# A change to a kernel

A Trainium2 kernel in Tile for eight cores. Each change is traced through the code before it is run; then its result is given, and at the end why.

## The inputs

From the reference program:

~~~python
D_MODEL = 1024
BATCH = 1
SEQ = 512
DEPTH = 2
GRID_W = 64
CTX_LEN = 256
RET_HEADS = 4
RET_DIM = 64
RET_W = RET_HEADS * RET_DIM
RET_CHUNK = 128
MLA_HEADS = 8
MLA_NOPE = 64
MLA_ROPE = 32
MLA_V = 64
MLA_Q_RANK = 256
MLA_KV_RANK = 128
MLA_W = MLA_HEADS * MLA_V
POOL_GROUPS = 4
POOL_WINDOWS = (2, 4, 8, 16)
POOL_W = D_MODEL - RET_W - MLA_W
POOL_GDIM = POOL_W // POOL_GROUPS
MIX_W = RET_W + MLA_W + POOL_W
IN_SIZES = (RET_W, RET_W, RET_W, RET_W, MLA_Q_RANK, MLA_KV_RANK, MLA_ROPE, POOL_W)
IN_W = sum(IN_SIZES)
D_FF = 4 * D_MODEL
Q_BLOCK = 128
ROPE_BASE = 10000.0
EPS = 1e-6
kernel_name = "hybrid_retention_mla_pool_dit"
_drawn_inputs = setup_float32
def setup_float32(seed: int = 0) -> dict:
    key = jax.random.key(0)
    ks = jax.random.split(key, 20)
    f32 = jnp.float32
    def nrm(k, shape, fan_in):
        return jax.random.normal(k, shape, f32) * (fan_in ** -0.5)
    def gain(k, shape):
        return 1.0 + 0.02 * jax.random.normal(k, shape, f32)
    base = 1.0 - 2.0 ** (-5.0 - jnp.arange(RET_HEADS, dtype=f32))
    logit = jnp.log(base) - jnp.log1p(-base)
    ret_decay_logit = jnp.broadcast_to(logit, (DEPTH, 2, RET_HEADS)) + 0.1 * jax.random.normal(ks[12], (DEPTH, 2, RET_HEADS), f32)
    return {
        "x": jax.random.normal(ks[0], (BATCH, SEQ, D_MODEL), f32),
        "c": jax.random.normal(ks[1], (BATCH, D_MODEL), f32),
        "ctx": jax.random.normal(ks[2], (BATCH, CTX_LEN, D_MODEL), f32),
        "c_ctx": jax.random.normal(ks[3], (D_MODEL,), f32),
        "w_ada": nrm(ks[4], (DEPTH, D_MODEL, 6 * D_MODEL), D_MODEL),
        "b_ada": 0.01 * jax.random.normal(ks[5], (DEPTH, 6 * D_MODEL), f32),
        "norm_mix": gain(ks[6], (DEPTH, D_MODEL)),
        "w_in": nrm(ks[7], (DEPTH, D_MODEL, IN_W), D_MODEL),
        "q_norm": gain(ks[8], (DEPTH, MLA_Q_RANK)),
        "w_uq": nrm(ks[9], (DEPTH, MLA_Q_RANK, MLA_HEADS * (MLA_NOPE + MLA_ROPE)), MLA_Q_RANK),
        "kv_norm": gain(ks[10], (DEPTH, MLA_KV_RANK)),
        "w_ukv": nrm(ks[11], (DEPTH, MLA_KV_RANK, MLA_HEADS * (MLA_NOPE + MLA_V)), MLA_KV_RANK),
        "ret_decay_logit": ret_decay_logit,
        "w_pool": nrm(ks[13], (DEPTH, POOL_GROUPS, POOL_GDIM, POOL_GDIM), POOL_GDIM),
        "pool_scale": 1.0 + 0.1 * jax.random.normal(ks[14], (DEPTH, POOL_W), f32),
        "w_out": nrm(ks[15], (DEPTH, MIX_W, D_MODEL), MIX_W),
        "norm_mlp": gain(ks[16], (DEPTH, D_MODEL)),
        "w_ff1": nrm(ks[17], (DEPTH, D_MODEL, D_FF), D_MODEL),
        "w_ff2": nrm(ks[18], (DEPTH, D_FF, D_MODEL), D_FF),
        "norm_final": gain(ks[19], (D_MODEL,)),
    }
def setup_float32(seed=0):
    import zlib
    import numpy as np
    out = dict(_drawn_inputs(seed))
    spreads = {}
    factors = {'norm_mix': 4.255, 'q_norm': 8.0, 'kv_norm': 8.0, 'norm_mlp': 2.839, 'norm_final': 2.899}
    for name, (base, spread) in spreads.items():
        noise = np.random.default_rng([zlib.crc32(name.encode()), seed]).standard_normal(out[name].shape)
        drawn = base * np.exp(spread * noise) if base else spread * noise
        out[name] = __import__('jax').numpy.asarray(drawn.astype(out[name].dtype))
    for name, factor in factors.items():
        out[name] = (out[name] * factor).astype(out[name].dtype)
    return out
def setup_inputs():
    return {k: jnp.asarray(v).astype(jnp.bfloat16) for k, v in setup_float32(0).items()}
~~~

## The kernel

This version passes the check below. Parts that the changes do not touch are left out, as marked.

~~~python
from contextlib import ExitStack
import numpy as np
import concourse.bass as bass
from concourse import mybir
from concourse.masks import make_identity
BF = mybir.dt.bfloat16
F32 = mybir.dt.float32
H16 = mybir.dt.float16
A = mybir.AluOpType
AF = mybir.ActivationFunctionType
X = mybir.AxisListType.X
EPS = 1e-6
# ... lines 13 to 31 left out
def _tables():
# ... lines 33 to 36 left out
    qk = np.concatenate([np.concatenate([c / 8, c], 0), np.concatenate([s / 8, s], 0)], 1)
# ... lines 38 to 43 left out
    perm = np.zeros((128, 128))
# ... lines 45 to 50 left out
        for length, n, off in ((512, 256, 0), (256, 128, 1024)):
# ... lines 52 to 64 left out
def kernel(tc, ins, outs):
    nc = tc.nc
    t_fin, t_qk, t_q, t_kpe, t_perm, t_band = _tables()
    d_qk = nc.inline_tensor(t_qk, name="tab_qk")
    d_q = nc.inline_tensor(t_q, name="tab_q")
    d_kpe = nc.inline_tensor(t_kpe, name="tab_kpe")
    d_perm = nc.inline_tensor(t_perm, name="tab_perm")
# ... lines 72 to 79 left out
    sb = es.enter_context(tc.sbuf_pool(name="sb", bufs=1))
    psa = es.enter_context(tc.psum_pool(name="psa", bufs=2))
    psb = es.enter_context(tc.psum_pool(name="psb", bufs=4))
    V, S, T, G, SP = nc.vector, nc.scalar, nc.tensor, nc.gpsimd, nc.sync
    sync_dep = mybir.DependencyInfo(mybir.DependencyClass.Sync, mybir.DependencyReason.DATA)
    pid = nc.partition_id()
    hf = pid // 4
    hd = pid % 4
    def after(i, *deps):
        for d in deps:
            tc.add_manual_dep(i.ins, d.ins.name, sync_dep, reason="pace")
        return i
    def pA():
        return psa.tile([128, 1024], F32, name="pA", tag="A")
    def pB():
        return psb.tile([128, 512], F32, name="pB", tag="B")
    def st(shape, dt, name, l=""):
        return sb.tile(shape, dt, name=f"{name}{l}", tag=name)
# ... lines 98 to 102 left out
    xt = sb.tile([96, 1024], BF, name="xt")
    wAg = sb.tile([128, 8, 256], BF, name="wAg")
    wAc = sb.tile([128, 8, 416], BF, name="wAc")
    wB = sb.tile([128, 8, 256], BF, name="wB")
# ... lines 107 to 111 left out
    tabqk = sb.tile([128, 1024], H16, name="tabqk")
    tabq = sb.tile([128, 512], H16, name="tabq")
    tabk = sb.tile([128, 64], H16, name="tabk")
    perm = sb.tile([128, 128], H16, name="perm")
# ... lines 116 to 118 left out
    pscale = sb.tile([128, 2], BF, name="pscale")
# ... lines 120 to 123 left out
        return SP.dma_start(out=wAc[:, k0:k1], in_=win(l)[:, k0:k1, 1024:1440])
    def load_wag(l):
        return SP.dma_start(out=wAg[:], in_=win(l)[:, :, 768:1024])
    def load_wb(l, c, src):
        return SP.dma_start(out=wB[:, :, c:c + 64], in_=win(l)[:, :, bass.ds(hd * 64 + src, 64)])
    def load_small(l):
        src = ins["w_uq"][l].rearrange("(k p) n -> p k n", p=128)
        a = SP.dma_start(out=wuq[:, :, 0:96], in_=src[:, :, bass.ds(pid * 96, 96)])
        b = SP.dma_start(out=wukv[:], in_=ins["w_ukv"][l, :, bass.ds(pid * 128, 128)])
        return a, b
    def load_wout(l, i):
        src = ins["w_out"][l]
        if i < 2:
            return SP.dma_start(out=wout[0:64, 4 * i:4 * i + 4, :], in_=src[256 + 256 * i:512 + 256 * i, :].rearrange("(r p) n -> p r n", p=64))
        off = hf * 768 if i == 2 else 768 - hf * 768
        return SP.dma_start(out=wout[64:128, 4 * i - 8:4 * i - 4, :], in_=src[bass.ds(off, 256), :].rearrange("(r p) n -> p r n", p=64))
    def load_w1(l, k0, k1):
        return SP.dma_start(out=w1[:, k0:k1, :], in_=ins["w_ff1"][l].rearrange("(k p) n -> p k n", p=128)[:, k0:k1, :])
    def load_w2(l, k0, k1):
        return SP.dma_start(out=w2[:, k0:k1, :], in_=ins["w_ff2"][l].rearrange("(k p) n -> p k n", p=128)[:, k0:k1, :])
    def load_ada(l, j0, j1):
        return SP.dma_start(out=ada[:, j0 * 1024:j1 * 1024], in_=ins["w_ada"][l, :, j0 * 1024:j1 * 1024])
    SP.dma_start(out=crow[0:1, :], in_=ins["c"][:, :])
    SP.dma_start(out=crow[1:2, :], in_=ins["c_ctx"][:].unsqueeze(0))
    load_ada(0, 0, 2)
    S.dma_start(out=xt[0:64, :], in_=ins["x"][0])
    S.dma_start(out=xt[64:96, :], in_=ins["ctx"][0])
    S.preload_act_table_set("natural_log_exp_and_others")
    SP.dma_start(out=hbase[:], in_=d_base[bass.ds(pid, 1)].rearrange("o p n -> (o p) n"))
    S.dma_start(out=dec[:], in_=ins["ret_decay_logit"][:, :, :].rearrange("l d h -> (l d h)").unsqueeze(0))
    SP.dma_start(out=rows1[0:96, :], in_=ins["b_ada"][:, :].rearrange("l (r p) -> (l r) p", p=128))
    SP.dma_start(out=rows1[96:112, :], in_=ins["norm_mix"][:, :].rearrange("l (r p) -> (l r) p", p=128))
    load_wac(0, 0, 4)
    SP.dma_start(out=rows1[112:128, :], in_=ins["norm_mlp"][:, :].rearrange("l (r p) -> (l r) p", p=128))
    SP.dma_start(out=rows2[0:8, :], in_=ins["norm_final"][:].rearrange("(r p) -> r p", p=128))
    SP.dma_start(out=rows2[8:12, :], in_=ins["q_norm"][:, :].rearrange("l (r p) -> (l r) p", p=128))
    SP.dma_start(out=rows2[12:14, :], in_=ins["kv_norm"][:, :])
# ... lines 161 to 164 left out
    ones = {}
    for n in (1024, 256, 128, 64):
        ones[n] = sb.tile([128, 128], BF, name=f"ones{n}")
# ... lines 168 to 171 left out
    vv = sb.tile([128, 6, 128], H16, name="vv")
    hL = sb.tile([128, 8, 512], H16, name="hL")
# ... lines 174 to 177 left out
    mixr = [sb.tile([128, 8, t], H16, name=f"mixr{t}") for t in (96, 64)]
    LATP = ((0, 3), (3, 6), (6, 8))
    CTXP = ((0, 4), (4, 8))
    ffrL = [sb.tile([128, 8, (b - a) * 64], H16, name=f"ffrL{a}") for a, b in LATP]
    ffrC = [sb.tile([128, 8, (b - a) * 32], H16, name=f"ffrC{a}") for a, b in CTXP]
    modg = [sb.tile([128, 8, n], F32, name=f"modg{i}") for i, n in enumerate((32, 64, 96))]
# ... lines 184 to 197 left out
    def send(dst, src, repeat=None, rearrange=None, sync=None, sizes=None):
        s = sems.pop(0)
        inc = cc.remote_dma_broadcast_einops(dst, src, remote_sem=s, repeat=repeat, rearrange=rearrange, sizes=sizes)
        trig = cc.last_trigger
        cc.wait_inc(s, inc, acquire=[dst if sync is None else sync])
        return trig
# ... lines 204 to 210 left out
    nfin = cT[:, 128:136]
# ... lines 212 to 219 left out
    def mods_send(j0, j1, dst):
        p = pB()
        n = (j1 - j0) * 16
        for m in range(j0 * 8, j1 * 8):
            o = (m - j0 * 8) * 2
            T.matmul(p[:, o:o + 2], lhsT=ada[:, m * 128:(m + 1) * 128], rhs=scb[:], start=True, stop=True)
        ms = st([128, n], F32, f"ms{n}")
        ms_inst.append(V.tensor_copy(ms[:], p[:, 0:n]))
        return send(dst[:], ms[:], repeat="R p f -> S p R f")
# ... lines 229 to 240 left out
    TT = (64, 32)
    C0 = (0, 64)
    x = [sb.tile([128, 8, n], F32, name=f"x{n}") for n in TT]
    xg = [sb.tile([128, 8, n], F32, name=f"xg{n}") for n in TT]
    sq = [sb.tile([128, 8, n], BF, name=f"sq{n}") for n in TT]
    h = [sb.tile([128, 8, n], H16, name=f"h{n}") for n in TT]
    def build_lg():
        pd = pB()
        T.matmul(pd[:, 0:16], lhsT=one_row[:], rhs=dec[:], start=True, stop=True)
        V.tensor_copy(dsel[:].unsqueeze(2), pd[:, 0:16].rearrange("p (a h) -> p a h", h=4)[:, :, bass.ds(hd, 1)])
        S.activation(dab[:], dsel[:], AF.Abs)
        S.activation(dab[:], dab[:], AF.Exp, scale=-1.0)
        S.activation(dab[:], dab[:], AF.Ln, bias=1.0)
    def build_lg2():
        V.scalar_tensor_tensor(lg[:], dsel[:], 0.0, dab[:], A.min, A.subtract)
        V.tensor_scalar(nlg[:], lg[:], -1.0, None, A.mult)
        V.tensor_scalar(lgb[:], lg[:], hbase[:, 0:1], None, A.mult)
        lgb1 = lgb[:].rearrange("p (l d) -> p l d", d=2)[:, :, 1]
        V.tensor_scalar(lgb1, lgb1, -1.0, None, A.mult)
# ... lines 260 to 263 left out
    lgb = sb.tile([128, 4], F32, name="lgb")
    dpos = sb.tile([128, 1280], H16, name="dpos")
    def build_pos(op, dst):
        for lo, hi, c in ((0, 1024, 0), (1024, 1280, 1)):
            V.tensor_scalar(dst[:, lo:hi], io[:, lo:hi], hbase[:, c:c + 1], 0.0, A.add, op)
    D = [sb.tile([128, 1792], H16, name="D")] * 2
    E1 = sb.tile([128, 1280], H16, name="E1")
    E2 = sb.tile([128, 1280], H16, name="E2")
    E3 = sb.tile([128, 1024], H16, name="E3")
    def decay_exp_a(l):
        n = 1280 if l == 0 else 1024
        S.activation(E1[:, 0:n], dpos[:, 0:n], AF.Exp, scale=lg[:, 2 * l:2 * l + 1])
        S.activation(E2[:, 0:n], io[:, 0:n], AF.Exp, scale=nlg[:, 2 * l + 1:2 * l + 2])
# ... lines 277 to 287 stand in the diff
    for g in range(2):
        S.copy(x[g][:], px[:, :, C0[g]:C0[g] + TT[g]])
    for g in range(2):
# ... lines 291 to 296 stand in the diff
        for k in range(8):
            T.matmul(pn[:, C0[g]:C0[g] + TT[g]], lhsT=ones[1024][:], rhs=sq[g][:, k, :], start=k == 0, stop=k == 7)
    r0 = st([128, 96], F32, "rn")
    S.activation(r0[:], pn[:, 0:96], AF.Ln, bias=eps[:])
    S.activation(r0[:], r0[:], AF.Exp, scale=-0.5)
    T.transpose(pt[:, 0:128], rows1[:], ident[:])
    T.transpose(pt[:, 128:142], rows2[:], ident[0:14, 0:14])
    S.copy(cT[:, 0:142], pt[:, 0:142])
# ... lines 305 to 318 stand in the diff
        S.activation(r[:], pn[:, o:o + TT[g]], AF.Ln, bias=eps[:])
        S.activation(r[:], r[:], AF.Exp, scale=-0.5)
        return r
    def norm_apply(r, g, k0, k1, shift):
        shp = [128, k1 - k0, TT[g]]
        V.tensor_tensor(xg[g][:, k0:k1], xg[g][:, k0:k1], r[:].unsqueeze(1).to_broadcast(shp), A.mult)
        V.tensor_tensor(h[g][:, k0:k1], xg[g][:, k0:k1], shift[:, k0:k1, g:g + 1].to_broadcast(shp), A.add)
        dst = (hL, hC)[g]
        return send_tok(dst[:, k0:k1], h[g][:, k0:k1])
    silug = sb.tile([128, 4, 96], H16, name="silug")
    def prep_weights(l):
        wk2 = st([128, 8, 64], BF, "wk2", l)
        V.tensor_copy(wk2[:, :, 0:32], wAc[:, :, 384:416])
        V.tensor_copy(wk2[:, :, 32:48], wAc[:, :, 400:416])
        V.tensor_copy(wk2[:, :, 48:64], wAc[:, :, 384:400])
        return wk2
    def prep_uq():
        V.tensor_copy(wuq[:, :, 96:112], wuq[:, :, 80:96])
        V.tensor_copy(wuq[:, :, 112:128], wuq[:, :, 64:80])
    def prep_v(l):
        wvm = st([128, 8], F32, "wvm", l)
        V.tensor_reduce(wvm[:], wB[:, :, 128:192], axis=X, op=A.add)
        V.tensor_scalar(wvm[:], wvm[:], 1.0 / 64.0, None, A.mult)
        wvu = st([128, 8, 128], H16, "wvu", l)
        V.tensor_tensor(wvu[:, :, 0:64], wB[:, :, 128:192], wvm[:].unsqueeze(2).to_broadcast([128, 8, 64]), A.subtract)
        G.tensor_copy(wvu[:, :, 64:128], wB[:, :, 192:256])
        return wvu
    kt_inst = []
    def own_stage(l, g, wk2):
        n = TT[g]
        ms = (2,) if l == 1 and g == 1 else (2, 0, 1)
        pc = pB()
# ... lines 351 to 366 left out
        if g == 0:
            kt = st([128, 64], F32, "kt", l)
            kt_inst.append(V.tensor_tensor(kt[64:128, :], pk[0:64, 0:64], tabk[64:128, :], A.mult))
            V.tensor_tensor(kpx[64:96, :], kt[64:96, :], kt[96:128, :], A.add)
        else:
            V.tensor_copy(kpx[64:96, :], pk[0:32, 0:n])
        rc = st([128, 2, n], F32, f"rc{n}", l)
        q0 = 0 if m0 == 0 else 1
        S.activation(rc[:, q0:2], p2[:, 0:128].rearrange("p (m t) -> p m t", t=64)[:, q0:2, 0:n], AF.Ln, bias=eps[:])
        S.activation(rc[:, q0:2], rc[:, q0:2], AF.Exp, scale=-0.5)
        cn = st([128, 3, n], H16, f"cn{n}", l)
        for m in ms:
            gcol = 136 + 2 * l + m if m < 2 else 140 + l
            V.scalar_tensor_tensor(cn[:, m], pcv[:, m], cT[:, gcol:gcol + 1], rc[:, m // 2], A.mult, A.mult)
        dst = (cL, cC)[g]
        send_tok(dst[:, m0:3], cn[:, m0:3])
        kd = kf[64:96, 0:512] if g == 0 else kf[64:96, 512:768]
        return send(kd.rearrange("p (r t) -> p r t", r=8), kpx[64:96, :], repeat="R p f -> S p R f", sync=kd)
    def gate_stage(l):
        pg = pB()
        for i in range(2):
            for g in range(2 - l):
                for k in range(8):
                    T.matmul(pg[:, i * 128 + C0[g]:i * 128 + C0[g] + TT[g]], lhsT=wAg[:, k, i * 128:i * 128 + 128], rhs=h[g][:, k, :], start=k == 0, stop=k == 7)
        Tq = 96 if l == 0 else 64
        pgv = pg[:, 0:256].rearrange("p (i t) -> p i t", t=128)[:, :, 0:Tq]
        sg_ = st([128, 2, 96], F32, "sg", l)
        sg = sg_[:, :, 0:Tq]
        S.activation(sg, pgv, AF.Exp, scale=-1.0)
        S.activation(sg, sg, AF.Ln, bias=1.0)
        S.activation(sg, sg, AF.Exp, scale=-1.0)
        sv = silug[64:128, :, 0:Tq].rearrange("p (i e) t -> p e i t", e=2)
        for e in range(2):
            V.tensor_tensor(sv[:, e], pgv[e * 64:e * 64 + 64], sg[e * 64:e * 64 + 64], A.mult)
# ... lines 401 to 424 stand in the diff
            T.matmul(qk[:, 0:256], lhsT=wB[:, k, 0:128], rhs=hC[:, k, :], start=k == 0, stop=k == 7)
        S.copy(M.kh[:, 512:768], qk[64:128, 0:256])
        if M.l == 0:
            S.mul(M.qh[:, 256:384], qk[0:64, bass.ds(hf * 128, 128)], 0.125)
    def v_proj(M, t0, t1):
        vu = pB()
        for t in range(t0, t1):
            for k in range(8):
                lt = hL[:, k, t * 128:t * 128 + 128] if t < 4 else hC[:, k, t * 128 - 512:t * 128 - 384]
                T.matmul(vu[:, (t - t0) * 128:(t - t0) * 128 + 128], lhsT=lt, rhs=M.wvu[:, k, :], start=k == 0, stop=k == 7)
        S.copy(M.vus[:, t0:t1], vu[:, 0:(t1 - t0) * 128].rearrange("p (a b) -> p a b", b=128))
    def mla_lat(M):
        l = M.l
        qa = pB()
        for m in range(2):
            T.matmul(qa[:], lhsT=wuq[:, m, :], rhs=cL[:, m, :], start=m == 0, stop=m == 1)
        kn = pB()
        T.matmul(kn[0:64, :], lhsT=wukv[:, 0:64], rhs=cL[:, 2, :], start=True, stop=True)
        pv = pB()
        for t in range(4):
            T.matmul(pv[:, t * 64:t * 64 + 64], lhsT=cL[:, 2, t * 128:t * 128 + 128], rhs=wukv[:, 64:128], start=True, stop=True)
        M.qf = st([128, 768], H16, "qf", l)
        qt = st([128, 512], F32, "qt", l)
        S.mul(M.qf[0:64, 0:512], qa[0:64, :], qscale)
        V.tensor_tensor(qt[64:128, :], qa[64:128, :], tabq[64:128, :], A.mult)
        V.tensor_tensor(M.qf[64:96, 0:512], qt[64:96, :], qt[96:128, :], A.add)
        S.copy(kf[0:64, 0:512], kn[0:64, :])
        S.copy(vv[:, 0:4, 0:64], pv[:, 0:256].rearrange("p (a b) -> p a b", b=64))
    def mla_ctx(M):
        kn = pB()
# ... lines 455 to 461 left out
        pv = pB()
# ... lines 463 to 465 left out
    def pool_stage(M):
        l = M.l
        n = 384 if l == 0 else 256
        pp = pB()
        for t in range(4):
            T.matmul(pp[0:64, 0:256], lhsT=M.vus[:, t, 64:128], rhs=band[:, t * 256:t * 256 + 256], start=t == 0, stop=t == 3)
        if l == 0:
            for t in range(2):
                T.matmul(pp[0:64, 256:384], lhsT=M.vus[:, 4 + t, 64:128], rhs=band[:, 1024 + t * 128:1152 + t * 128], start=t == 0, stop=t == 1)
        pls = st([64, 384], H16, "pls", l)
        S.copy(pls[:, 0:n], pp[0:64, 0:n])
        M.pls = pls
    def pool_out(M):
        l = M.l
        n = 384 if l == 0 else 256
        py = pB()
        T.matmul(py[64:128, 0:n], lhsT=wpool[:, l, :], rhs=M.pls[:, 0:n], start=True, stop=True)
        V.tensor_scalar(M.mix[64:128, bass.ds(4 - hf * 4, 4), 0:64], py[64:128, 0:256].rearrange("p (r t) -> p r t", t=64), pscf[64:128, l:l + 1], None, A.mult)
        if l == 0:
            V.tensor_scalar(M.mix[64:128, bass.ds(4 - hf * 4, 4), 64:96], py[64:128, 256:384].rearrange("p (r t) -> p r t", t=32), pscf[64:128, l:l + 1], None, A.mult)
    def scores(M, t):
        s = pA()
        lq = M.qf[0:96, t * 128:t * 128 + 128]
        if t < 4:
            T.matmul(s[:, 0:512], lhsT=lq, rhs=kf[0:96, 0:512], start=True, stop=True)
            T.matmul(s[:, 512:768], lhsT=lq, rhs=kf[0:96, 512:768], start=True, stop=True)
        else:
            T.matmul(s[:, 0:256], lhsT=lq, rhs=kf[0:96, 512:768], start=True, stop=True)
        n = 768 if t < 4 else 256
        V.tensor_reduce(mxz[:, t, 96:97], s[:, 0:n], axis=X, op=A.max)
    def max_row(M, i):
        p = pB()
        for u in range(2):
            T.matmul(p[0:97, u * 128:u * 128 + 128], lhsT=mxz[:, 2 * i + u, :], rhs=ident[:], start=True, stop=True)
        S.mul(M.qf[96:97, i * 256:i * 256 + 256], p[96:97, 0:256], -1.0)
    def probs(M, i, jp):
        p = pB()
        for u in range(2):
            j = 2 * jp + u
# ... lines 505 to 533 stand in the diff
            for u in range(2):
                t = 2 * i + u
                T.matmul(s[:, u * 256:u * 256 + 256], lhsT=M.kh[:, t * 128:t * 128 + 128], rhs=M.qh[:, 0:256], start=True, stop=True)
            V.tensor_tensor(M.SA[:, i * 512:i * 512 + 512], s[:], D[M.l][:, i * 512:i * 512 + 512], A.mult)
        else:
            for u in range(2):
                T.matmul(s[:, u * 128:u * 128 + 128], lhsT=M.kh[:, 512 + u * 128:640 + u * 128], rhs=M.qh[:, 256:384], start=True, stop=True)
            V.tensor_tensor(M.SA[:, 1536:1792], s[:, 0:256], D[M.l][:, 1536:1792], A.mult)
    def ret_pv(M):
        L0 = M.l == 0
        M.pr = pr = pB()
        for t in range(6):
            T.matmul(pr[64:128, 0:256], lhsT=M.vus[:, t, 0:64], rhs=M.SA[:, t * 256:t * 256 + 256], start=t == 0, stop=t == 5)
        if L0:
            for t in range(2):
                T.matmul(pr[64:128, 256:384], lhsT=M.vus[:, 4 + t, 0:64], rhs=M.SA[:, 1536 + t * 128:1664 + t * 128], start=t == 0, stop=t == 1)
        n = 384 if L0 else 256
        M.sqr = st([128, 384], BF, "sqr", M.l)
        S.activation(M.sqr[64:128, 0:n], pr[64:128, 0:n], AF.Square)
    def ret_out(M):
        L0 = M.l == 0
        n = 384 if L0 else 256
        pw = pB()
        T.matmul(pw[64:128, 0:n], lhsT=ones[64][64:128, 0:64], rhs=M.sqr[64:128, 0:n], start=True, stop=True)
        rr = st([128, 384], F32, "rr", M.l)
        S.activation(rr[64:128, 0:n], pw[64:128, 0:n], AF.Ln, bias=eps[64:128])
        S.activation(rr[64:128, 0:n], rr[64:128, 0:n], AF.Exp, scale=-0.5)
        mix, pr = M.mix, M.pr
        V.tensor_tensor(mix[64:128, bass.ds(hf * 4, 4), 0:64], pr[64:128, 0:256].rearrange("p (r t) -> p r t", t=64), rr[64:128, 0:256].rearrange("p (r t) -> p r t", t=64), A.mult)
        if L0:
            V.tensor_tensor(mix[64:128, bass.ds(hf * 4, 4), 64:96], pr[64:128, 256:384].rearrange("p (r t) -> p r t", t=32), rr[64:128, 256:384].rearrange("p (r t) -> p r t", t=32), A.mult)
    def new_mix(l):
        M = Mix()
        M.l = l
# ... lines 568 to 626 stand in the diff
        gs = (0, 1) if L0 else (0,)
        mr = mixr[l]
        V.tensor_tensor(mr[64:128, bass.ds(hf * 4, 4), :], mr[64:128, bass.ds(hf * 4, 4), :], silug[64:128, :, 0:Tq], A.mult)
# ... lines 630 to 636 stand in the diff
                m = 2 * mp + u
                for r in range(8):
                    T.matmul(po[:, u * 128:u * 128 + Tq], lhsT=wout[:, r, m * 128:m * 128 + 128], rhs=mr[:, r, :], start=r == 0, stop=r == 7)
            for g in gs:
                for u in range(2):
                    m = 2 * mp + u
                    V.scalar_tensor_tensor(x[g][:, m], po[:, u * 128 + C0[g]:u * 128 + C0[g] + TT[g]], modf[l][:, 2, m, g:g + 1], x[g][:, m], A.mult, A.add)
            if mp:
                tail(mp - 1)
        tail(3)
        r = norm_rstd(pn, 0)
        sh = modf[l][:, 3]
        norm_apply(r, 0, 0, 4, sh)
        norm_apply(r, 0, 4, 8, sh)
        if L0:
            r = norm_rstd(pn, 1, off=512)
            norm_apply(r, 1, 0, 8, sh)
    def relu2(act, m, c, p):
        S.activation(act[:, m, c], p, AF.Relu, scale=1.0 / 16.0)
        V.tensor_tensor(act[:, m, c], act[:, m, c], act[:, m, c], A.mult)
    def w1_piece(act, m, g):
        p = pB()
        n, src, c = (512, hL, slice(0, 512)) if g == 0 else (256, hC, slice(512, 768))
        for k in range(8):
            T.matmul(p[:, 0:n], lhsT=w1[:, k, m * 128:m * 128 + 128], rhs=src[:, k, :], start=k == 0, stop=k == 7)
        relu2(act, m, c, p[:, 0:n])
    def w1_lat(act):
        pa = pA()
        for k in range(8):
            for m in range(2):
                T.matmul(pa[:, m * 512:m * 512 + 512], lhsT=w1[:, k, m * 128:m * 128 + 128], rhs=hL[:, k, :], start=k == 0, stop=k == 7)
        for m in range(2):
            relu2(act, m, slice(0, 512), pa[:, m * 512:m * 512 + 512])
        w1_piece(act, 2, 0)
        w1_piece(act, 3, 0)
    def w2_piece(rhs, n, m, dst, scale, alt):
        p = pB()
        for k in range(4):
            T.matmul(p[:, 0:n], lhsT=w2[:, k, m * 128:m * 128 + 128], rhs=rhs(k), start=k == 0, stop=k == 3)
        pv = p[:, 0:n].rearrange("p (r t) -> p r t", r=8)
        if alt:
            V.tensor_scalar(dst, pv, scale, None, A.mult)
        else:
            S.activation(dst, pv, AF.Copy, scale=scale)
    def ff_send(dst, src):
        return send(dst, src.rearrange("p r m t -> p r (m t)"), rearrange="R p S f -> S p R f")
    def ff_reduce(fr, g, a, b, n, tok):
        pz = pA()
        for r in range(8):
            T.matmul(pz[:, 0:(b - a) * n], lhsT=ident[:], rhs=fr[:, r, :], start=r == 0, stop=r == 7)
        xv = x[g][:, a:b, tok:tok + n]
        V.tensor_tensor(xv, pz[:, 0:(b - a) * n].rearrange("p (m t) -> p m t", t=n), xv, A.add)
    def scale2(l):
        g2s = st([128, 8, 2], F32, "g2s", l)
        V.tensor_scalar(g2s[:], modf[l][:, 5], 256.0, None, A.mult)
        return g2s
    def ffn0(g2s, gain, wk2):
        act = st([128, 4, 768], H16, "act", 0)
# ... lines 695 to 700 stand in the diff
        fsC = [st([128, 8, b - a, 32], H16, f"fsC{a}") for a, b in CTXP]
        pi = 0
        for m in range(8):
            a, b = LATP[pi]
            w2_piece(lambda k: act[:, k, 0:512], 512, m, fsL[pi][:, :, m - a], g2s[:, m, 0:1], m % 2)
# ... lines 706 to 713 stand in the diff
                after(d, trig_l)
# ... lines 715 to 755 stand in the diff
            V.tensor_tensor(av, av, av, A.mult)
        pa = pA()
        for k in range(8):
            for m in range(2):
                T.matmul(pa[:, m * 512:m * 512 + 512], lhsT=w1[:, k, m * 128:m * 128 + 128], rhs=hL[:, k, :], start=k == 0, stop=k == 7)
        for m in range(2):
            relu1(m, pa[:, m * 512:m * 512 + 512])
        for m in (2, 3):
            p = pB()
# ... lines 765 to 781 stand in the diff
        def w2t(j, hh):
            p = pB()
            for k in range(4):
                T.matmul(p[:], lhsT=act[:, k, j * 128:j * 128 + 128], rhs=w2[:, k, hh * 512:hh * 512 + 512], start=k == 0, stop=k == 3)
            if hh == 0:
                S.copy(fs[j][:, 0:512], p[:])
            else:
                V.tensor_copy(fs[j][:, 512:1024], p[:])
                send(fr[j], fs[j][:], rearrange="R (S t) f -> S (R t) f", sizes={"t": 16})
        def red(j):
            z = pA()
            for b in range(8):
                T.matmul(z[:, 0:128], lhsT=sel[:, 112 - 16 * b:240 - 16 * b], rhs=fr[j][:, b * 128:b * 128 + 128], start=b == 0, stop=b == 7)
            y = xt_[j]
            t = st([128, 128], F32, f"zt{j % 2}")
            V.tensor_tensor(t[:], z[:, 0:128], g2t[:], A.mult)
            V.tensor_tensor(y[:], t[:], y[:], A.add)
            ss = st([128, 1], F32, f"ss{j}")
            s2 = st([128, 128], F32, f"s2{j % 2}")
            S.activation(s2[:], y[:], AF.Square, accum_out=ss[:])
            V.tensor_tensor(y[:], y[:], nft[:], A.mult)
            zs[j] = ss
        def fin(j):
            z = pA()
            T.matmul(z[:, 0:1], lhsT=avg[:], rhs=zs[j][:], start=True, stop=True)
            r = st([128, 1], F32, f"rf{j}")
            S.activation(r[:], z[:, 0:1], AF.Ln, bias=eps[:])
            S.activation(r[:], r[:], AF.Exp, scale=-0.5)
            fo = st([128, 128], BF, f"fo{j}")
            V.tensor_scalar(fo[:], xt_[j][:], r[:], None, A.mult)
            send(ofin[j], fo[:], repeat="R (b t) c -> S (R t) b c", sizes={"t": 16})
# ... lines 813 to 829 left out
        for j in range(4):
            eng = SP if j % 2 == 0 else S
            eng.dma_start(out=ov[j], in_=wout[:, j, :])
    pscf = sb.tile([128, 2], F32, name="pscf")
    mods_recv(0, 0, 2, modg[0])
    gain1 = make_gain(0, 1, 96, "gain1_0")
    trig_h = None
    for k0, k1, g in ((0, 4, 0), (4, 8, 0), (0, 8, 1)):
        shp = [128, k1 - k0, TT[g]]
        V.tensor_tensor(xg[g][:, k0:k1], xg[g][:, k0:k1], gain1[:, k0:k1, g:g + 1].to_broadcast(shp), A.mult)
        V.tensor_tensor(h[g][:, k0:k1], xg[g][:, k0:k1], modf[0][:, 0, k0:k1, g:g + 1].to_broadcast(shp), A.add)
        if g == 0:
            t_ = send_tok(hL[:, k0:k1], h[0][:, k0:k1])
            trig_h = trig_h or t_
# ... lines 844 to 866 stand in the diff
    SP.dma_start(out=band[:], in_=d_band[bass.ds(pid, 1)].rearrange("o p n -> (o p) n"))
    for l in range(2):
        SP.dma_start(out=pscale[64:128, l:l + 1], in_=ins["pool_scale"][l, bass.ds(hd * 64, 64)].unsqueeze(1))
        SP.dma_start(out=wpool[:, l, :], in_=ins["w_pool"][l, bass.ds(hd, 1)].rearrange("o p n -> (o p) n"))
    load_wag(0)
# ... lines 872 to 888 stand in the diff
        load_ada(1, 0, 6)
# ... lines 890 to 912 stand in the diff
    wk2 = prep_weights(1)
    prep_uq()
    M, trig = ffn0(scale2(0), gain1, wk2)
# ... lines 916 to 922 stand in the diff
    ffn1()
    es.close()
~~~

## The check

Each version is built for the chip and then run in the instruction-level simulator with its race detector on. The run must end, and the outputs must be finite and agree with the reference within bounds. A version can fail by a data race, a semaphore race, a deadlock, NaN or inf, wrong values, a read of memory that it has not written, or a refusal by the build. The simulator fills memory that was never written with NaN and refuses most reads of bytes that still belong to an earlier tile. Tile gives a tile its slot at its first write; tiles of one tag take their slots in the order in which the code first writes them, while other ready work may be reordered; a deadlock over slots is found when the kernel is built. The race detector takes semaphore waits and drains, with what follows from them, as order. Queue order serves between TensorE's matmuls and transposes, except in the row-tile case below; on another engine it does not order a compute instruction's write after an earlier compute instruction's read, whatever the distance. It also counts as data races, when nothing orders them, two engines on one PSUM bank and 32-partition quadrant, reads included; two matmuls from different row tiles of one tiling mode into one bank and quadrant; and two Pool instructions in which different Q7 cores both read or both write the same 16 partitions, the cores being counted from each operand's start partition. A wait on an engine's compute instruction covers its earlier compute instructions. Most reads of SBUF or PSUM bytes last written under another tensor's name are refused, padding included.

## Change 1, to the kernel above

~~~diff
--- before.py
+++ after.py
@@ -277,11 +277,12 @@
     def decay_exp_b(l):
         S.activation(E3[:, 0:512], iof[:], AF.Exp, scale=lg[:, 2 * l:2 * l + 1], bias=lgb[:, 2 * l:2 * l + 1])
         S.activation(E3[:, 512:1024], iob[:], AF.Exp, scale=lg[:, 2 * l + 1:2 * l + 2], bias=lgb[:, 2 * l + 1:2 * l + 2])
-    def decay_mul(l, eng):
-        eng.tensor_tensor(D[l][:, 0:1024], E1[:, 0:1024], E2[:, 0:1024], A.mult)
+    def decay_mul(l):
+        G.tensor_tensor(D[l][:, 0:1024], E1[:, 0:1024], E2[:, 0:1024], A.mult)
         if l == 0:
-            eng.tensor_tensor(D[l][:, 1536:1792], E1[:, 1024:1280], E2[:, 1024:1280], A.mult)
-        eng.tensor_tensor(D[l][:, 1024:1536], E3[:, 0:512], E3[:, 512:1024], A.add)
+            G.tensor_tensor(D[l][:, 1536:1792], E1[:, 1024:1280], E2[:, 1024:1280], A.mult)
+    def decay_add(l):
+        G.tensor_tensor(D[l][:, 1024:1536], E3[:, 0:512], E3[:, 512:1024], A.add)
     px = psb.tile([128, 8, 96], BF, name="px", tag="B")
     for k in range(8):
         T.transpose(px[:, k, :], xt[:, k * 128:(k + 1) * 128], ident[0:96, 0:96])
@@ -291,6 +292,8 @@
         S.activation(sq[g][:], x[g][:], AF.Square)
     mods_send(0, 2, modg[0])
     after(load_wac(0, 4, 8), ms_inst[0])
+    load_wb(0, 0, 0)
+    load_wb(0, 64, 256)
     SP.dma_start(out=tabk[64:128, :], in_=d_kpe[bass.ds(pid, 1)].rearrange("o p n -> (o p) n"))
     pn = pB()
     for g in range(2):
@@ -305,14 +308,13 @@
     for g in range(2):
         c = slice(C0[g], C0[g] + TT[g])
         V.tensor_tensor(xg[g][:], x[g][:], r0[:, c].unsqueeze(1).to_broadcast([128, 8, TT[g]]), A.mult)
-    def norm_piece(pn, g, k0, k1, gain, eng=None, off=None):
+    def norm_sq(g, k0, k1, gain):
+        S.activation(sq[g][:, k0:k1], x[g][:, k0:k1], AF.Square)
+        V.tensor_tensor(xg[g][:, k0:k1], x[g][:, k0:k1], gain[:, k0:k1, g:g + 1].to_broadcast([128, k1 - k0, TT[g]]), A.mult)
+    def norm_sum(pn, g, k0, k1, off=None):
         o = C0[g] if off is None else off
-        c = slice(o, o + TT[g])
-        S.activation(sq[g][:, k0:k1], x[g][:, k0:k1], AF.Square)
-        if gain is not None:
-            (eng or V).tensor_tensor(xg[g][:, k0:k1], x[g][:, k0:k1], gain[:, k0:k1, g:g + 1].to_broadcast([128, k1 - k0, TT[g]]), A.mult)
         for k in range(k0, k1):
-            T.matmul(pn[:, c], lhsT=ones[1024][:], rhs=sq[g][:, k, :], start=k == 0, stop=k == 7)
+            T.matmul(pn[:, o:o + TT[g]], lhsT=ones[1024][:], rhs=sq[g][:, k, :], start=k == 0, stop=k == 7)
     def norm_rstd(pn, g, off=None):
         o = C0[g] if off is None else off
         r = st([128, TT[g]], F32, f"rn{g}")
@@ -401,24 +403,27 @@
     qscale = 96.0 ** -0.5
     class Mix:
         pass
-    def qk_lat(M):
+    def qk_lat(M, parts=((0, 8),), mid=None):
         l = M.l
         qk = pB()
-        for k in range(8):
-            T.matmul(qk[:], lhsT=wB[:, k, 0:128], rhs=hL[:, k, :], start=k == 0, stop=k == 7)
+        for i, (k0, k1) in enumerate(parts):
+            if i:
+                mid()
+            for k in range(k0, k1):
+                T.matmul(qk[:], lhsT=wB[:, k, 0:128], rhs=hL[:, k, :], start=k == 0, stop=k == 7)
         M.qks = st([128, 512], H16, "qks", l)
         S.copy(M.qks[:], qk[:])
-        M.rt1 = st([128, 512], H16, "rt1", l)
-        V.tensor_tensor(M.rt1[:], M.qks[:], tabqk[:, 0:512], A.mult)
         M.qh = st([64, 384], H16, "qh", l)
         M.kh = st([64, 768], H16, "kh", l)
     def qk_rope(M):
         pp = pB()
         T.matmul(pp[:], lhsT=perm[:], rhs=M.qks[:], start=True, stop=True)
+        rt1 = st([128, 512], H16, "rt1", M.l)
         rt2 = st([128, 512], H16, "rt2", M.l)
+        V.tensor_tensor(rt1[:], M.qks[:], tabqk[:, 0:512], A.mult)
         V.tensor_tensor(rt2[:], pp[:], tabqk[:, 512:1024], A.mult)
-        V.tensor_tensor(M.qh[:, 0:256], M.rt1[0:64, bass.ds(hf * 256, 256)], rt2[0:64, bass.ds(hf * 256, 256)], A.add)
-        V.tensor_tensor(M.kh[:, 0:512], M.rt1[64:128, :], rt2[64:128, :], A.add)
+        V.tensor_tensor(M.qh[:, 0:256], rt1[0:64, bass.ds(hf * 256, 256)], rt2[0:64, bass.ds(hf * 256, 256)], A.add)
+        V.tensor_tensor(M.kh[:, 0:512], rt1[64:128, :], rt2[64:128, :], A.add)
     def qk_ctx(M):
         qk = pB()
         for k in range(8):
@@ -505,29 +510,27 @@
             T.matmul(p[:, u * 256:u * 256 + 256], lhsT=kf[0:97, j * 128:j * 128 + 128], rhs=M.qf[0:97, i * 256:i * 256 + 256], start=True, stop=True)
         pv = p[:].rearrange("p (u q) -> p u q", u=2)
         if i < 2:
-            S.activation(M.PT[:, 2 * jp:2 * jp + 2, i * 256:i * 256 + 256], pv, AF.Exp)
+            S.activation(M.PT[i][:, 2 * jp:2 * jp + 2, :], pv, AF.Exp)
         else:
             S.activation(M.PTc[:], pv, AF.Exp)
     def pv_mm(M, i):
-        c = slice(i * 256, i * 256 + 256)
-        po = M.po[:, 512 * i:512 * i + 256] if i < 2 else pB()[:, 0:256]
-        M.pos[i] = po
+        po = M.pos[i] = (pA() if i < 2 else pB())[:, 0:256]
         if i < 2:
             for t in range(6):
-                T.matmul(po, lhsT=vv[:, t, :], rhs=M.PT[:, t, c], start=t == 0, stop=t == 5)
+                T.matmul(po, lhsT=vv[:, t, :], rhs=M.PT[i][:, t, :], start=t == 0, stop=t == 5)
         else:
             for t in range(2):
                 T.matmul(po, lhsT=vv[:, 4 + t, :], rhs=M.PTc[:, t, :], start=t == 0, stop=t == 1)
     def pv_out(M, i):
-        c = slice(i * 256, i * 256 + 256)
         po = M.pos[i]
-        S.activation(M.rl[64:128, c], po[64:128], AF.Ln)
-        S.activation(M.rl[64:128, c], M.rl[64:128, c], AF.Exp, scale=-1.0)
+        rl = M.rl[i][64:128, :]
+        S.activation(rl, po[64:128], AF.Ln)
+        S.activation(rl, rl, AF.Exp, scale=-1.0)
         if i < 2:
             dst, n = M.mix[0:64, 4 * i:4 * i + 4, 0:64], 64
         else:
             dst, n = M.mix[0:64, :, 64:96], 32
-        V.tensor_tensor(dst, po[0:64].rearrange("p (r t) -> p r t", t=n), M.rl[64:128, c].rearrange("p (r t) -> p r t", t=n), A.mult)
+        V.tensor_tensor(dst, po[0:64].rearrange("p (r t) -> p r t", t=n), rl.rearrange("p (r t) -> p r t", t=n), A.mult)
     def ret_scores(M, i):
         s = pB()
         if i < 3:
@@ -568,59 +571,76 @@
         M.pos = {}
         M.mix = st([128, 8, 96 if l == 0 else 64], H16, f"mix{l}")
         M.vus = st([128, 6, 128], H16, "vus", l)
-        M.PT = st([128, 6, 512], H16, "PT", l)
+        M.PT = [st([128, 6, 256], H16, f"PT{i}", l) for i in range(2)]
         M.PTc = st([128, 2, 256], H16, "PTc", l) if l == 0 else None
         M.SA = st([128, 1792], H16, "SA", l)
-        M.rl = st([128, 768], F32, "rl", l)
+        M.rl = [st([128, 256], F32, f"rl{i}", l) for i in range(3 - l)]
         return M
-    def attend(M, early, mid1, mid2, late):
-        l = M.l
-        L0 = l == 0
+    def attend0(M, early, mid1, mid2, late):
         scores(M, 0)
         scores(M, 1)
         early()
-        v_proj(M, 0, 2)
         max_row(M, 0)
         scores(M, 2)
         for jp in range(3):
             probs(M, 0, jp)
         scores(M, 3)
+        v_proj(M, 0, 2)
         v_proj(M, 2, 4)
-        qk_ctx(M)
         max_row(M, 1)
-        ret_scores(M, 0)
+        scores(M, 4)
         for jp in range(3):
             probs(M, 1, jp)
+        scores(M, 5)
+        qk_ctx(M)
+        ret_scores(M, 0)
+        max_row(M, 2)
         ret_scores(M, 1)
+        probs(M, 2, 2)
         v_proj(M, 4, 6)
+        pv_mm(M, 0)
         ret_scores(M, 2)
-        if L0:
-            scores(M, 4)
-            scores(M, 5)
-            ret_scores(M, 3)
+        ret_scores(M, 3)
+        pv_out(M, 0)
+        pv_mm(M, 1)
+        pool_stage(M)
+        pv_out(M, 1)
+        ret_pv(M)
+        pv_mm(M, 2)
+        pool_out(M)
+        ret_out(M)
         mid1()
+        pv_out(M, 2)
+        trig = send(mixr[0][:], M.mix[:], rearrange="R p S f -> S p R f")
+        res = mid2()
+        gate_stage(0)
+        late()
+        return trig, res
+    def attend1(M):
+        scores(M, 0)
+        scores(M, 1)
+        qk_ctx(M)
+        max_row(M, 0)
+        scores(M, 2)
+        for jp in range(3):
+            probs(M, 0, jp)
+        scores(M, 3)
+        ret_scores(M, 0)
+        v_proj(M, 4, 6)
+        max_row(M, 1)
+        ret_scores(M, 1)
+        for jp in range(3):
+            probs(M, 1, jp)
+        ret_scores(M, 2)
         pool_stage(M)
-        M.po = pA()
         pv_mm(M, 0)
         ret_pv(M)
         pv_out(M, 0)
-        if L0:
-            max_row(M, 2)
         pool_out(M)
         pv_mm(M, 1)
         ret_out(M)
-        if L0:
-            probs(M, 2, 2)
         pv_out(M, 1)
-        if L0:
-            pv_mm(M, 2)
-            pv_out(M, 2)
-        trig = send(mixr[l][:], M.mix[:], rearrange="R p S f -> S p R f")
-        res = mid2()
-        if L0:
-            gate_stage(l)
-        late()
-        return trig, res
+        return send(mixr[1][:], M.mix[:], rearrange="R p S f -> S p R f")
     def out_proj(l, gain2):
         L0 = l == 0
         Tq = 96 if L0 else 64
@@ -630,7 +650,8 @@
         pn = pA()
         def tail(mp):
             for g in gs:
-                norm_piece(pn, g, 2 * mp, 2 * mp + 2, gain2, off=512 * g)
+                norm_sq(g, 2 * mp, 2 * mp + 2, gain2)
+                norm_sum(pn, g, 2 * mp, 2 * mp + 2, off=512 * g)
         for mp in range(4):
             po = pB()
             for u in range(2):
@@ -695,6 +716,9 @@
         decay_exp_a(1)
         decay_exp_b(1)
         M = new_mix(1)
+        M.wvu = prep_v(1)
+        decay_mul(1)
+        decay_add(1)
         w1_lat(act)
         w1_piece(act, 0, 1)
         fsL = [st([128, 8, b - a, 64], H16, f"fsL{a}") for a, b in LATP]
@@ -706,8 +730,6 @@
             if m == b - 1:
                 trig_l = ff_send(ffrL[pi][:], fsL[pi][:])
                 pi += 1
-        M.wvu = prep_v(1)
-        decay_mul(1, V)
         for i in range(4):
             d = load_wout(1, i)
             if i == 0:
@@ -715,41 +737,63 @@
         cin = lambda k: act[:, k, 512:768]
         def ctx_w2(m):
             q = m // 4
-            w2_piece(cin, 256, m, fsC[q][:, :, m - 4 * q], g2s[:, m, 1:2], m % 2)
+            w2_piece(cin, 256, m, fsC[q][:, :, m - 4 * q], g2s[:, m, 1:2], False)
             if m % 4 == 3:
                 ff_send(ffrC[q][:], fsC[q][:])
         ff_reduce(ffrL[0], 0, 0, 3, 64, 0)
         w1_piece(act, 1, 1)
         ff_reduce(ffrL[1], 0, 3, 6, 64, 0)
         w1_piece(act, 2, 1)
+        norm_sq(0, 0, 3, gain)
+        w1_piece(act, 3, 1)
+        norm_sq(0, 3, 6, gain)
+        ff_reduce(ffrL[2], 0, 6, 8, 64, 0)
         pn = pB()
-        norm_piece(pn, 0, 0, 3, gain)
-        w1_piece(act, 3, 1)
-        norm_piece(pn, 0, 3, 6, gain)
-        ff_reduce(ffrL[2], 0, 6, 8, 64, 0)
         ctx_w2(0)
+        norm_sum(pn, 0, 0, 3)
+        norm_sum(pn, 0, 3, 6)
+        norm_sq(0, 6, 8, gain)
         ctx_w2(1)
-        norm_piece(pn, 0, 6, 8, gain)
+        norm_sum(pn, 0, 6, 8)
         r = norm_rstd(pn, 0)
+        ctx_w2(2)
+        ctx_w2(3)
         sh = modf[1][:, 0]
         norm_apply(r, 0, 0, 4, sh)
         norm_apply(r, 0, 4, 8, sh)
-        for m in range(2, 8):
+        for m in range(4, 8):
             ctx_w2(m)
         own_stage(1, 0, wk2)
         ff_reduce(ffrC[0], 1, 0, 4, 32, 0)
-        qk_lat(M)
-        ff_reduce(ffrC[1], 1, 4, 8, 32, 0)
-        norm_piece(pn, 1, 0, 8, gain)
+        norm_sq(1, 0, 4, gain)
+        def mid():
+            ff_reduce(ffrC[1], 1, 4, 8, 32, 0)
+            norm_sum(pn, 1, 0, 4)
+            norm_sq(1, 4, 8, gain)
+        qk_lat(M, ((0, 4), (4, 8)), mid)
+        norm_sum(pn, 1, 4, 8)
         r = norm_rstd(pn, 1)
         norm_apply(r, 1, 0, 8, sh)
         mla_lat(M)
+        trig = own_stage(1, 1, wk2)
         qk_rope(M)
+        v_proj(M, 0, 2)
+        v_proj(M, 2, 4)
         gate_stage(1)
-        trig = own_stage(1, 1, wk2)
         return M, trig
     def ffn1():
         act = st([128, 4, 768], H16, "act", 1)
+        def flip(src, name):
+            tmp = sb.tile([128, 8, 16], F32, name=f"{name}f", tag=f"flip{len(name) % 2}")
+            V.tensor_copy(tmp[:], src)
+            p = pB()
+            T.transpose(p[:, 0:128], tmp[:].rearrange("p k t -> p (k t)"), ident32[:])
+            dst = sb.tile([128, 128], F32, name=name)
+            S.copy(dst[:], p[:, 0:128])
+            return dst
+        xt_ = [flip(x[0][:, :, 16 * j:16 * j + 16], f"xt{j}") for j in range(4)]
+        g2t = flip(g2r[:].unsqueeze(2).to_broadcast([128, 8, 16]), "g2t")
+        nft = flip(nfin.unsqueeze(2).to_broadcast([128, 8, 16]), "nft")
         def relu1(m, p):
             av = act[:, m, 0:512]
             S.activation(av.rearrange("p (j s t) -> p s j t", j=4, s=8), p.rearrange("p (s j t) -> p s j t", s=8, j=4), AF.Relu, scale=1.0 / 16.0)
@@ -765,17 +809,6 @@
             for k in range(8):
                 T.matmul(p[:], lhsT=w1[:, k, m * 128:m * 128 + 128], rhs=hL[:, k, :], start=k == 0, stop=k == 7)
             relu1(m, p[:])
-        def flip(src, name):
-            tmp = sb.tile([128, 8, 16], F32, name=f"{name}f", tag=f"flip{len(name) % 2}")
-            V.tensor_copy(tmp[:], src)
-            p = pB()
-            T.transpose(p[:, 0:128], tmp[:].rearrange("p k t -> p (k t)"), ident32[:])
-            dst = sb.tile([128, 128], F32, name=name)
-            S.copy(dst[:], p[:, 0:128])
-            return dst
-        xt_ = [flip(x[0][:, :, 16 * j:16 * j + 16], f"xt{j}") for j in range(4)]
-        g2t = flip(g2r[:].unsqueeze(2).to_broadcast([128, 8, 16]), "g2t")
-        nft = flip(nfin.unsqueeze(2).to_broadcast([128, 8, 16]), "nft")
         fs = [sb.tile([128, 1024], H16, name=f"fsF{j}", tag=("fsL0", "fsL3", "fsL6", "fsC0")[j]) for j in range(4)]
         fr = [t[:].rearrange("p r f -> p (r f)")[:, 0:1024] for t in (ffrL[0], ffrL[1], ffrL[2], ffrC[0])]
         zs = {}
@@ -844,23 +877,24 @@
     wk2 = prep_weights(0)
     after(load_small(0)[0], trig_h)
     SP.dma_start(out=tabq[64:128, :], in_=d_q[:, :])
+    SP.dma_start(out=perm[:], in_=d_perm[:, :])
+    SP.dma_start(out=tabqk[:], in_=d_qk[:, :])
     build_lg()
     build_pos(A.max, dpos)
-    trig_c = own_stage(0, 0, wk2)
-    trig_c2 = own_stage(0, 1, wk2)
-    prep_uq()
     build_lg2()
     build_pos(A.min, io)
-    after(load_wb(0, 0, 0), kt_inst[0])
-    load_wb(0, 64, 256)
-    SP.dma_start(out=perm[:], in_=d_perm[:, :])
-    SP.dma_start(out=tabqk[:], in_=d_qk[:, :])
-    load_wb(0, 128, 512)
+    trig_c = own_stage(0, 0, wk2)
+    after(load_wb(0, 128, 512), kt_inst[0])
     load_wb(0, 192, 1440)
+    own_stage(0, 1, wk2)
+    prep_uq()
+    decay_exp_a(0)
     M = new_mix(0)
+    qk_lat(M)
     mla_lat(M)
     mla_ctx(M)
-    M.wvu = prep_v(0)
+    decay_exp_b(0)
+    decay_mul(0)
     trig_hc = send_tok(hC[:], h[1][:])
     load_ada(0, 2, 4)
     load_ada(0, 4, 6)
@@ -872,17 +906,15 @@
     load_wac(1, 0, 8)
     for i in range(4):
         load_wout(0, i)
-    def qk0():
-        qk_lat(M)
-        decay_exp_a(0)
-        decay_exp_b(0)
+    def v0():
+        M.wvu = prep_v(0)
+        decay_add(0)
         qk_rope(M)
-        decay_mul(0, V)
-    def late0():
-        mods_send(0, 6, modg[2])
     sel = sb.tile([128, 240], H16, name="sel")
     avg = sb.tile([128, 128], F32, name="avg")
     ident32 = sb.tile([128, 128], F32, name="ident32")
+    def late0():
+        mods_send(0, 6, modg[2])
     def mods0():
         V.tensor_copy(pscf[64:128, :], pscale[64:128, :])
         mods_send(2, 6, modg[1])
@@ -890,23 +922,23 @@
     def mods0b():
         mods_recv(0, 2, 6, modg[1])
         return make_gain(0, 4, 112, "gain2_0")
-    trig_mix, gain2 = attend(M, qk0, mods0, mods0b, late0)
+    trig_mix, gain2 = attend0(M, v0, mods0, mods0b, late0)
     for k in range(4):
         d = load_w1(0, 2 * k, 2 * k + 2)
         if k == 0:
             after(d, trig_mix)
+    load_small(1)
+    load_wb(1, 0, 0)
+    load_wb(1, 64, 256)
+    load_wb(1, 128, 512)
+    load_wb(1, 192, 1440)
+    load_wag(1)
     out_proj(0, gain2)
     after(load_w2(0, 0, 2), cc.last_trigger)
     SP.dma_start(out=sel[:], in_=d_sel[:, :])
     SP.dma_start(out=avg[:], in_=d_avg[:, :])
     G.tensor_copy(ident32[:], ident[:])
     load_w2(0, 2, 4)
-    load_small(1)
-    load_wag(1)
-    load_wb(1, 0, 0)
-    load_wb(1, 64, 256)
-    load_wb(1, 128, 512)
-    load_wb(1, 192, 1440)
     mods_recv(1, 0, 6, modg[2])
     gain1 = make_gain(1, 1, 104, "gain1_1")
     gain2 = make_gain(1, 4, 120, "gain2_1")
@@ -916,7 +948,7 @@
     after(load_w1(1, 0, 8), trig)
     load_w2(1, 0, 4)
     mla_ctx(M)
-    attend(M, lambda: None, lambda: None, lambda: None, lambda: None)
+    attend1(M)
     g2r = sb.tile([128, 8], F32, name="g2r")
     V.tensor_scalar(g2r[:], modf[1][:, 5, :, 0], 256.0, None, A.mult)
     out_proj(1, gain2)
~~~

### Trace

1. Hunks in order.
- `decay_mul` loses `eng`, runs on G, and its third instruction becomes `decay_add`. Touches D, E1, E2, E3.
- `load_wb(0, 0, 0)` and `load_wb(0, 64, 256)` move up behind the first `load_wac`: wB columns 0:128.
- `norm_piece` splits into `norm_sq` (sq, xg) and `norm_sum` (pn).
- `qk_lat` gains `parts` and `mid`; rt1 becomes local to `qk_rope`.
- PT and rl become tiles per index i; `M.po` goes, each `pv_mm` with i < 2 takes its own `pA()`.
- `attend` becomes `attend0` and `attend1` with new orders.
- `out_proj` calls the split norm.
- `ffn0`: `prep_v(1)`, `decay_mul(1)`, `decay_add(1)` earlier; norm pieces, `ctx_w2`, `own_stage(1, 1)` and `v_proj` reordered.
- `ffn1`: the `flip` block moves up.
- Top level: order of `build_lg2`, `own_stage`, wB loads, `qk_lat`, decay; `qk0` becomes `v0`; layer 1 loads of wuq, wukv, wB and wAg move before `out_proj(0)`.

2. Decay on G. Are the operands legal? E1, E2, E3 and D are SBUF tiles, `[128, ...]` H16, so no PSUM operand reaches GpSimd, which the Trainium skill's PSUM page forbids. All start at partition 0 over 128 partitions, so core k has the same 16 partitions in every operand. Layer 0 writes D columns 0:1024, 1536:1792, then 1024:1536 in `decay_add`: all 1792 are covered. `decay_add(0)` is called in `v0`, the `early` of `attend0`, and `ret_scores(M, 0)` is traced later. Its inputs: `decay_exp_b(0)` stands after `build_lg2()`, and `decay_exp_a(0)` after both `build_pos` calls. dpos is built from `io` before `build_pos(A.min, io)` overwrites it. Layer 1 writes 0:1536; `ret_scores` i = 0..2 reads exactly those.

3. Early wB loads. Is there any earlier reader of wB columns 0:128? None in layer 0, and `qk_lat(M)` is traced after them. `after(load_wb(0, 128, 512), kt_inst[0])` follows `own_stage(0, 0, wk2)`, whose g == 0 branch appends to `kt_inst`, so index 0 exists. `prep_v(0)` runs in `v0`, after both remaining wB loads. perm and tabqk are loaded before `qk_rope`, which now also reads tabqk for `rt1`.

4. The norm split in `ffn0`. `norm_sq(0, 0, 3)` follows `ff_reduce(ffrL[0])`, `norm_sq(0, 3, 6)` follows ffrL[1], and `norm_sq(0, 6, 8)` follows ffrL[2]. The sums run k = 0..2, 3..5, 6..7, with start at 0 and stop at 7. Group g = 1 starts in the same bank at columns 64:96 only after g = 0 has stopped and been read; its `first_mm` clears bits and not data. Within g = 1, k = 0..3 run in `mid`, and k = 4..7 after `qk_lat`, behind `norm_sq(1, 4, 8)`. The sum is complete. Pool A holds pn in one slot while `ff_reduce` uses the other; `qk` holds one slot of B across `mid`, which takes nothing from B. No slot cycle.

5. `qk_lat(M, ((0, 4), (4, 8)), mid)`: k = 0..3, then `mid()`, then k = 4..7 with start only at k == 0. The matmuls in between go to other tiles, hence other banks, so the qk bits survive. The default parts give one trip and never call `mid`.

6. Layer 1 loads before `out_proj(0)`. The readers in layer 0 are `mla_lat`, `mla_ctx`, `qk_ctx`, `prep_v` and `gate_stage(0)`, all traced inside or before `attend0`, hence earlier. Tile orders the DMA writes behind those reads. `prep_v(1)` in `ffn0` follows the wB loads, `prep_uq()` for layer 1 follows `load_small(1)`.

7. Remote writes to other cores. Can hL be overwritten while a peer still reads it? In layer 1 `v_proj(M, 0, 2)` and `(2, 4)` read hL before this core sends mix, and the next hL send needs every core's mixr[1]. That closes it. hC's reads in `attend0` follow the same chain through vus and kh, up to the hC send in `out_proj(0)`.

8. `attend0`, name by name. Program order after `early()`: max_row 0; scores 2; probs 0; scores 3; v_proj 0–4; max_row 1; scores 4; probs 1; scores 5; qk_ctx; ret_scores 0; max_row 2; ret_scores 1; probs 2; v_proj 4–6; pv_mm 0; ret_scores 2, 3; pv_out 0; pv_mm 1; pool_stage; pv_out 1; ret_pv; pv_mm 2; pool_out; ret_out; mid1; pv_out 2; send.
SA, vus and kh are filled before `ret_pv`. PT[0] is filled by three `probs(M, 0, jp)` before `pv_mm(M, 0)`, and PTc by `probs(M, 2, 2)` before `pv_mm(M, 2)`.

9. What did `mid1` produce? The call is `attend0(M, v0, mods0, mods0b, late0)`, so `mid1` is `mods0`, whose first line is `V.tensor_copy(pscf[64:128, :], pscale[64:128, :])`. Who reads pscf? `pool_out`: `V.tensor_scalar(M.mix[64:128, bass.ds(4 - hf * 4, 4), 0:64], ..., pscf[64:128, l:l + 1], None, A.mult)`. In the old `attend`, `mid1()` stood before `pool_stage(M)` and `pool_out(M)`, so the copy preceded the read. In `attend0`, `pool_out(M)` stands two calls before `mid1()`.

10. Does anything else write pscf first? Its tile line is `pscf = sb.tile([128, 2], F32, name="pscf")`, an allocation with no data. The DMA lines `SP.dma_start(out=pscale[64:128, l:l + 1], ...)` fill pscale, which is BF and another tile. Among the printed lines, `mods0` holds the only write of pscf, and the top level between the allocation and the `attend0` call is printed in full. Could scheduling lift the copy above the read? Dependencies follow traced order: the read is traced first, so the copy becomes a write after that read and must come later. On layer 0 with l = 0, all 64 partitions of column 0 are read unwritten; the second `tensor_scalar`, for columns 64:96, reads the same bytes.

11. The rest. In `attend1`, `pool_out` comes long after `mods0`, so layer 1 has pscf. Its six vus blocks are filled (0–4 in `ffn0`, 4–6 here), and rl has two entries for i = 0, 1. `flip` in `ffn1` reads x[0], g2r, nfin and ident32: x[0] is last updated in `out_proj(1)`, g2r is written before it, and ident32 by G after `out_proj(0)`. The flips now precede the act work, each taking one slot of B and releasing it after `S.copy`. These places close.

12. Weighing. One fault stands: in layer 0 `pool_out(M)` uses pscf as its per-partition scalar before the only copy that fills it. It is certain on every schedule, since traced order fixes read before write. The tile has no slot or data at that point, so the expected failure is a refusal over unwritten memory; a NaN flowing on from there would be its later sign only. The forecast is a read of never-written memory.

Verdict before the run: it reads memory that it has not written, or goes out of bounds (chance of passing: 3 in 100).

### Result

The version read memory that it had not written, or went out of bounds.

~~~text
concourse.bass_interp.WorkerFailure: Worker process crashed during simulation: 1 (exit code 1), 2 (exit code 1), 3 (exit code 1), 4 (exit code 1), 5 (exit code 1), 6 (exit code 1), 7 (exit code 1), 8 (exit code 1)
Worker 1 raised RuntimeError: Attempt to read data for sbuf tensor pscf_290 (id: 81) accessed memory that's uninitialized
(The other workers' errors are in this exception's `raised`, and on stderr.)
~~~

## Trying a fix

Steps 9 and 10 found this fault: `pscf_290` (id: 81), which Worker 1's line names, is their `pscf`, and all 8 workers crashed. The repair must trace its copy before `pool_out(M)`; ahead of `mods0`, it leaves the new order of `attend0` and `mid1()` intact.

~~~diff
--- before.py
+++ after.py
@@ -916,6 +916,6 @@
     def late0():
         mods_send(0, 6, modg[2])
+    V.tensor_copy(pscf[64:128, :], pscale[64:128, :])
     def mods0():
-        V.tensor_copy(pscf[64:128, :], pscale[64:128, :])
         mods_send(2, 6, modg[1])
         load_ada(1, 0, 6)
~~~

The copy is now traced after both `pscale` DMAs and before `attend0`, so both layers' reads of `pscf` wait for it. It fills both columns on partitions 64:128, all that `pool_out` reads. No tile, slot or send is added; VectorE may wait for the DMAs, which depend only on earlier work. The remaining risk is a second fault in the reordered stages that the early crash hid. Chance of passing: 85 in 100.

The patched version passed the check.

The pass confirms that copying `pscf` before `attend0` closes the uninitialized read, and that no fault behind it fails the check; the patched version was not run on a chip. The patch cures the fault: both `pool_out` calls now read a copy traced earlier. The order it adds is the one needed, and it gives up only the copy's later place inside `mid1()`. The printed code shows no other place to mend.

## Why change 1 failed

Tile takes dependencies from traced order, so a copy traced after a read can only become a write after that read. In the old `attend`, `mid1()` stood before `pool_stage(M)` and `pool_out(M)`, which protected the same lines. The deciding rule, that unwritten memory may as a rule not be read, comes from the message and the stated check. On a chip, by the code, layer 0 would scale its pool output by leftover bytes (not run).

The trace in hindsight. The forecast was right, by the right cause: steps 9 and 10 hold and decide the case.

Step 4 is false at "Pool A holds pn in one slot while `ff_reduce` uses the other": in `ffn0` the line is `pn = pB()`, so `pn` and `qk` both hold slots of B, two of the four in `psb`, and `ff_reduce` alone uses A at that point. Its conclusion on the sums does not depend on this. "No slot cycle" did rest on it; change 1's version, which was built and reached the simulator, bears that out, and so does the patched version, which passed with these lines unchanged.

Step 1 places the early wB loads "behind the first `load_wac`"; they stand directly behind the second, `load_wac(0, 4, 8)`. Step 6 leaves two readers out of its list, `qk_lat` for wB and `prep_uq` for wuq; both are traced before `attend0`, so its conclusion holds.

In step 12 "The tile has no slot or data at that point" was a guess about the slot; the message shows a read of an SBUF tensor. The result settles that step's doubt between refusal and NaN as a refusal. The failing run reached the simulator, so the build found no deadlock over slots, as step 4 concludes; the pass agrees with the other steps' conclusions as a whole, without testing any one alone.

To carry over. When a reordering changes the place of a call, a callback included, against other calls, list every tile it writes and check that each read that needs those values is still traced after it.
